# A change to a kernel

A Trainium2 kernel in raw Bass. Each change is traced through the code before it is run; then its result is given, and at the end why.

## The inputs

From the reference program:

~~~python
D_MODEL = 1024
BATCH = 1
SEQ = 256
DEPTH = 2
GRID_W = 64
CTX_LEN = 256
N_MIXERS = 3
NORM_EPS = 1e-6
CHUNK = 64
GLA_HEADS = 4
GLA_KEY = D_MODEL // 2
GLA_VAL = D_MODEL
GLA_DK = GLA_KEY // GLA_HEADS
GLA_DV = GLA_VAL // GLA_HEADS
GLA_RANK = 16
GLA_GATE_NORM = 16.0
GLA_IN = 2 * GLA_KEY + 2 * GLA_VAL + 2 * GLA_RANK
RW_HEAD = 64
RW_HEADS = D_MODEL // RW_HEAD
RW_DECAY_LORA = 64
RW_A_LORA = 64
RW_G_LORA = 160
RW_GN_EPS = 64e-5
MB_INNER = 2 * D_MODEL
MB_HEADDIM = 64
MB_HEADS = MB_INNER // MB_HEADDIM
MB_GROUPS = 4
MB_HPG = MB_HEADS // MB_GROUPS
MB_STATE = 128
MB_BC = MB_GROUPS * MB_STATE
MB_CONV_W = 5
MB_CONV_CH = MB_INNER + 2 * MB_BC
MB_IN = 2 * MB_INNER + 2 * MB_BC + 2 * MB_HEADS
D_FF = 2816
N_EXPERTS = 8
TOP_K = 2
D_FF_EXPERT = 3584
N_GLA = len(range(0, DEPTH, N_MIXERS))
N_RWKV = len(range(1, DEPTH, N_MIXERS))
N_MAMBA = len(range(2, DEPTH, N_MIXERS))
N_DENSE = len(range(0, DEPTH, 2))
N_MOE = len(range(1, DEPTH, 2))
~~~

The reference program's inputs, by name, type and shape:

~~~text
x: float32 [1, 256, 1024]
c: float32 [1, 1024]
ctx: float32 [1, 256, 1024]
c_ctx: float32 [1024]
mod_w: float32 [2, 1024, 6144]
mod_b: float32 [2, 6144]
norm_g: float32 [2, 4, 1024]
gla_w_in: float32 [1, 1024, 3104]
gla_w_g2: float32 [1, 2, 16, 512]
gla_b_g: float32 [1, 2, 512]
gla_norm_g: float32 [1, 256]
gla_w_out: float32 [1, 1024, 1024]
rw_mu: float32 [1, 6, 1024]
rw_w_rkv: float32 [1, 3, 1024, 1024]
rw_w_o: float32 [1, 1024, 1024]
rw_w0: float32 [1, 2, 1024]
rw_w1: float32 [1, 2, 1024, 64]
rw_w2: float32 [1, 2, 64, 1024]
rw_a0: float32 [1, 2, 1024]
rw_a1: float32 [1, 2, 1024, 64]
rw_a2: float32 [1, 2, 64, 1024]
rw_g1: float32 [1, 1024, 160]
rw_g2: float32 [1, 160, 1024]
rw_k_k: float32 [1, 1024]
rw_k_a: float32 [1, 1024]
rw_r_k: float32 [1, 16, 64]
rw_ln_g: float32 [1, 1024]
rw_ln_b: float32 [1, 1024]
mb_w_in: float32 [0, 1024, 5184]
mb_conv_w: float32 [0, 5, 3072]
mb_conv_b: float32 [0, 3072]
mb_dt_bias: float32 [0, 2, 32]
mb_a_log: float32 [0, 2, 32]
mb_d: float32 [0, 32]
mb_norm_g: float32 [0, 2048]
mb_w_out: float32 [0, 2048, 1024]
ff_w_gu: float32 [1, 1024, 5632]
ff_w_d: float32 [1, 2816, 1024]
moe_router: float32 [1, 1024, 8]
moe_w_gu: float32 [1, 8, 1024, 7168]
moe_w_d: float32 [1, 8, 3584, 1024]
~~~

## The kernel

This version passes the check below. Parts that the changes do not touch are left out, as marked.

~~~python
import concourse.bass as bass
from concourse import mybir
from contextlib import ExitStack
import itertools
import numpy as np
F32 = mybir.dt.float32
ALU = mybir.AluOpType
ACT = mybir.ActivationFunctionType
AX = mybir.AxisListType
P = 128
D = 1024
KT = D // P
SEG = 256
# ... lines 14 to 68 left out
NE, FE = 8, 3584
# ... lines 70 to 102 left out
def hybrid_backbone(nc, A, out):
    ctx = ExitStack()
    with ctx:
# ... lines 106 to 112 left out
        ring_arena = sb("ring_arena", RING * SLOT + ARENA)
# ... lines 114 to 118 left out
        ident = sb("ident", P)
        ones = sb("ones", P)
# ... lines 121 to 128 left out
        ps = [banks[:, 512 * i:512 * i + 512] for i in range(8)]
        def at(off, *dims):
            n = 1
            for d in dims:
                n *= d
            assert off + n <= ARENA, (off, n)
            v = arena[:, off:off + n]
            if len(dims) == 2:
                return v.rearrange("p (a b) -> p a b", a=dims[0])
            if len(dims) == 3:
                return v.rearrange("p (a b c) -> p a b c", a=dims[0], b=dims[1])
            return v
# ... lines 141 to 199 left out
        KAM = at(31968, HP)
        def by_pair(v):
            return v.rearrange("p (a b) -> p a b", a=HP)
        scan_tiles = [by_pair(arena[:, 18432 + 512 * n:18432 + 512 * n + 512]) for n in range(22) if not 8 <= n < 12]
        scan_tiles += [by_pair(ring[:, 512 * n:512 * n + 512]) for n in range(RING * SLOT // 512)]
        def double(n):
            return ring[:, 512 * n:512 * n + 1024].rearrange("p (a b) -> p a b", a=HP)
        WORK = []
        ring_tiles, arena_tiles = scan_tiles[18:], scan_tiles[:18]
        RING_NAMES = ("S", "SL", "TT6", "S5")
        ARENA_NAMES = ("Bt0", "Bt1", "Kt", "Lak", "Mrb", "Mrk", "W", "SA", "R")
        for d in range(2):
            WORK.append({name: double(8 * d + 2 * n) for n, name in enumerate(("AI0", "AI1", "Z0", "ZT"))})
            WORK[d].update(zip(RING_NAMES, ring_tiles[16 + d::2]))
            WORK[d].update(zip(ARENA_NAMES, arena_tiles[d::2]))
            WORK[d]["ST"] = X[:, :, CH * d:CH * d + CH]
        V_TOK = [by_pair(std[:, :]), by_pair(rstd[:, :])] + [X[:, :, CH * (2 + n):CH * (2 + n) + CH] for n in range(2)]
        U1 = sqn[:, :].rearrange("p (c a b) -> p c a b", c=SC, a=HP)
        E3 = [at(25088, SC, HP, CH), at(28416, SC, HP, CH)]
        GW2A, GW2B = at(4096, D), at(5120, D)
        HEAD_SUM = chunk_reset[:, 0:HP * 2 * HP].rearrange("p (a b) -> p a b", a=HP)
        HEAD_SPREAD = at(6144, HP, P)
        HEAD_STD, HEAD_RSTD = at(7168, SEG), at(7424, SEG)
        O3 = at(8192, KT, SEG)
        H3 = at(2048, KT, SEG)
        HTM = at(4096, 2, D)
        XG = at(6144, KT, CAP)
        HX = at(7040, FE // P, CAP)
        SX = at(10176, GT_N, CAP)
        YS = at(10960, D)
        HID_TM = at(10176, BLOCK)
        PG = at(11984, 2, CAP)
        PW = at(12208, 2, CAP)
        PWT = at(12432, SEG)
        YA = at(12688, 2, D)
        GAIN_ROW, GAIN_DIAG = [std[:, :], rstd[:, :]], at(7040, KT, P)
# ... lines 236 to 241 stand in the diff
        TRI = at(15216, NE, NE)
        SLOTS = at(15280, P)
        BEFORE = at(15408, P)
        MX = at(15536, 2)
        OT = at(2048, 2, D)
        OVER, BELOW, COUNT = (masks2[:, 16 * n:16 * n + MORE_PARTS] for n in range(3))
        EXPERT = masks2[:, 48:48 + MORE_PARTS].bitcast(mybir.dt.int32)
        COUNTS, SORT_KEY, RANK, ORDER, CAP_ROW, EXCESS, PLACE_ROW = (at(8704 + NE * n, NE) for n in range(7))
        SORT_GT, SORT_EQ, HOT, HOT_TMP = (at(8768 + NE * NE * n, NE, NE) for n in range(4))
        RK_SORTED, CMB_EXPERT = at(9024, 2, NE), at(9040, 2, NE)
        more_i = masks2[:, 64:64 + 2 * MORE_ITEMS + 1].bitcast(mybir.dt.int32)
        MORE_ON, MORE_PART = masks2[:, 96:96 + MORE_ITEMS], masks2[:, 112:112 + MORE_ITEMS]
        PICK = masks2[:, 128:128 + MORE_ITEMS * MORE_PARTS].rearrange("p (a b) -> p a b", a=MORE_ITEMS)
        def unit_places(w_o):
            places = [at(off, UNIT_SLOT) for off in (0, 17664, 19712, 25856, 27904)]
            places += [ring[:, SLOT * (c % RING):SLOT * (c % RING) + SLOT] for c in (w_o + 4, w_o + 5)]
            places += [at(29952, UNIT_SLOT)]
            places += [ring[:, SLOT * (c % RING):SLOT * (c % RING) + SLOT] for c in range(w_o, w_o + 4)]
            places += [at(off, UNIT_SLOT) for off in (21760, 23808, 2048)] + [sqn[:, :]]
            return places + [x_stream[:, UNIT_SLOT * i:UNIT_SLOT * i + UNIT_SLOT] for i in range(2)]
        AFTER_GATE, AFTER_W_O, AFTER_TURN, AFTER_RES = 7, 8, 14, 16
        def unit_number(n, kind, u):
            return UNITS * n + PLACE_IN_NEED[kind, u]
        def unit_view(kind, u, i):
            cols = 2 * GCOLS if kind == "gu" else 2 * D
            return unit_slots[i][:, 0:cols].rearrange("p (k n) -> p k n", k=2)
        def unit_slot(n, kind, u, first):
            return (unit_number(n, kind, u) if first else PLACE_IN_NEED[kind, u]) % UNIT_RING
        def unit_landed(n, kind, u, first):
            place = PLACE_IN_NEED[kind, u]
            if first:
                number = unit_number(n, kind, u)
                return 16 * (landed_before[number % UNIT_RING] + number // UNIT_RING + 1)
            per_item = len(range(place % UNIT_RING, UNITS, UNIT_RING))
            before = len(range(place % UNIT_RING, UNITS * NE, UNIT_RING)) - per_item * NE
            before += landed_before[place % UNIT_RING]
# ... lines 278 to 280 left out
        S = {n: sem(n) for n in (
            "x_in ctx_in x_norm vec_in small_in consts zeroed "
            "ff_mm x_t x_t_out vec_t vec_out csil csil_zero mod_mm mod_copy mod_sel mod_add mod_out "
            "sq_ready sq_used std_ready nt_ready h_ready post_done "
# ... lines 285 to 289 left out
            "h_tm h_tm_out rt_in logits ex_out sel pos route pg xg xg_out sil hid_tm hid_t hh pwt pwt_out yd_out sc sc_out res_t res_out gain_diag gain_mm gain_out fin_ss fin_ms fin_std unit_used "
# ... lines 291 to 342 left out
        def by_chunk(bank):
            return bank[:, 0:SEG].rearrange("p (c t) -> p c t", c=SC)
# ... lines 345 to 372 left out
        chunks, frees, first = [], [], {}
# ... lines 374 to 386 left out
        for name, col, r, at_pj, tiles in (("gla_v", 1024, 1, 13, 4), ("gla_r", 2048, 2, 33, 2)):
            for i, v in enumerate(cols256(w_in_gla[:, col:col + 1024], 4)):
                stream(f"{name}{i}", [v], "pj", at_pj + tiles * i, tiles)
                stream(f"mod{r}_{i}", mod_rounds(0, r)[2 * i:2 * i + 2], "mod_mm", 8 * r + 2 * i, 1)
# ... lines 391 to 397 left out
        for half in range(2):
            for i in range(10):
                stream(f"ff_d{half}_{i}", ffd_views[i:i + 1], "ffd", 10 * half + i, 1)
# ... lines 401 to 449 left out
        def _(sp):
# ... lines 451 to 491 left out
            def slot_given_up(i):
# ... lines 493 to 496 left out
                elif i == AFTER_TURN:
                    sp.wait_ge(S["h_tm"], 4)
# ... lines 499 to 525 left out
        def _(pool):
            g = nc.gpsimd
            n = [0]
            def link(ins):
                n[0] += 1
                ins.then_inc(S["p_chain"], 1)
                pool.wait_ge(S["p_chain"], n[0])
            g.memset(csil[0][:, :, :], 0.0).then_inc(S["csil_zero"], 1)
            link(g.memset(ident[:, :], 0.0))
            g.affine_select(out=ident[:, :], in_=ident[:, :], compare_op=ALU.not_equal, fill=1.0, base=0,
                            pattern=[[-1, P]], channel_multiplier=1).then_inc(S["consts"], 1)
            g.memset(ones[:, :], 1.0).then_inc(S["consts"], 1)
# ... lines 538 to 596 left out
                pool.wait_ge(dv_s[d], DVS.scanned(0))
            pool.dma_start(LG1[:, :, :], A["rw_g1"][0].rearrange("(k p) n -> p k n", p=P)).then_inc(S["rw_small"], 16)
            pool.wait_ge(S["sums"], 4 * SC)
            link(g.memset(HEAD_SUM[:, :, :], 1.0))
            for r in range(2):
                half = HEAD_SUM[CH * r:CH * r + CH, :, :]
                g.affine_select(out=half, in_=half, compare_op=ALU.is_equal, fill=0.0, base=-r,
                                pattern=[[-2, HP], [1, 2 * HP]], channel_multiplier=0).then_inc(S["head_sets"], 1)
            for d in range(2):
                pool.wait_ge(pe_s[d], all_scanned)
                pool.wait_ge(dv_s[d], DVS.scanned(1))
            pool.dma_start(GW2A[:, :], A["rw_g2"][0, 0:P, :]).then_inc(S["rw_small"], 16)
            pool.dma_start(GW2B[0:GRK - P, :], A["rw_g2"][0, P:GRK, :]).then_inc(S["rw_small"], 16)
            pool.dma_start(RT[:, :, :], A["moe_router"][0].rearrange("(k p) n -> p k n", p=P)).then_inc(S["rt_in"], 16)
            spread = HEAD_SPREAD[0:2 * HP, :, :].rearrange("p a (r c) -> p a r c", r=2)
            link(g.memset(HEAD_SPREAD[0:2 * HP, :, :], 1.0))
            g.affine_select(out=spread, in_=spread, compare_op=ALU.is_equal, fill=0.0, base=0,
                            pattern=[[-2, HP], [-1, 2], [0, CH]], channel_multiplier=1).then_inc(S["head_sets"], 1)
            pool.wait_ge(S["post_done"], 4 * KT)
            link(g.memset(TRI[:, :, :], 1.0))
            link(g.memset(BEFORE[:, :], 1.0))
            link(g.memset(YA[:, :, :], 0.0))
            link(g.memset(PWT[:, :], 0.0))
            g.affine_select(out=TRI[:, :, :], in_=TRI[:, :, :], compare_op=ALU.is_gt, fill=0.0, base=0,
                            pattern=[[1, NE], [-1, NE]], channel_multiplier=0).then_inc(S["consts"], 1)
            g.affine_select(out=BEFORE[:, :], in_=BEFORE[:, :], compare_op=ALU.is_gt, fill=0.0, base=0,
                            pattern=[[1, P]], channel_multiplier=-1).then_inc(S["consts"], 1)
            g.iota(SLOTS[:, :], pattern=[[1, P]], base=0, channel_multiplier=0, allow_small_or_imprecise_dtypes=True).then_inc(S["consts"], 1)
            for e in range(NE):
                g.memset(PLACE_ROW[:, e:e + 1], float(PLACES[e]))
                ins = g.memset(CAP_ROW[:, e:e + 1], float(CAPS[e]))
            ins.then_inc(S["consts"], 1)
        @block.tensor
        def _(pe):
            T = nc.tensor
            def stat(n, k, width, bank=7):
# ... lines 633 to 638 stand in the diff
            pe.wait_ge(S["consts"], 6)
            pe.wait_ge(S["vec_in"], 16 * sum(len(p) for p in PACKS))
            for n, pack in enumerate(PACKS):
                rows = sum(r for _, r in pack)
                T.transpose(ps[6][:, n * P:n * P + rows], packs[0:rows, n, :], ident[0:rows, 0:rows]).then_inc(S["vec_t"], 1)
            for name in ("ctx_in", "x_in"):
                pe.wait_ge(S[name], 16)
            def turn_x(k):
                if k >= 6:
                    pe.wait_ge(S["x_t_out"], k - 5)
                for t in range(4):
                    ins = T.transpose(ps[k % 6][:, t * P:t * P + P], x_tm[:, t, k * P:k * P + P], ident[:, :])
                ins.then_inc(S["x_t"], 1)
            def turn_x_hat(k):
                pe.wait_ge(S["x_norm"], 10)
                n = KT + k
                if n < KT + 6:
                    pe.wait_ge(S["x_t_out"], n - 5)
                else:
                    pe.wait_ge(S["nt_ready"], n - KT - 5)
                for t in range(4):
                    ins = T.transpose(ps[n % 6][:, t * P:t * P + P], x_hat[:, t, k * P:k * P + P], ident[:, :])
                ins.then_inc(S["x_t"], 1)
            def mod_step(r, k, bank):
                if r in (1, 2, 5):
                    cid = first[f"mod{r}_{k // 2}"] + k % 2
                else:
                    cid = first[f"mod4_{k}"] if r == 4 else first[f"mod{r}"] + k
                arrived(pe, cid)
                w = slot(cid, 4)
                for j in range(4):
                    ins = T.matmul(bank[32 * j:32 * j + 32, :], csil[0 if r < 3 else 1 if r == 3 else 2][:, k, :], w[:, j, :],
                                   start=(k == 0), stop=(k == KT - 1))
                ins.then_inc(S["mod_mm"], 1)
            def mod_select(r, bank):
                pe.wait_ge(S["mod_copy"], r + 1)
                pick = ident[:, :].rearrange("p (j b) -> p j b", b=32)[:, :, 0:2]
                for c in range(4):
                    ins = T.matmul(bank[:, 0:32].rearrange("p (j c s) -> p j c s", j=4, c=4)[:, :, c, :],
# ... lines 678 to 716 left out
            project(first["gla_k"], H, TOK, 2, first_k=lambda k: pe.wait_ge(S["h_ready"], k + 1))
# ... lines 718 to 731 left out
            def keys_by_token(d):
                pe.wait_ge(S["gla_prep_v"], 5 * d + 5)
                for t in range(4):
# ... lines 735 to 737 left out
                    for h in range(GH):
                        ins = T.transpose(ps[6 + n % 2][:, h * P:h * P + P], E[:, h, t * P:t * P + P], ident[:, :])
# ... lines 740 to 768 left out
            def head_sums(h):
                for vt in range(2):
                    pe.wait_ge(S["fn_sq"], 2 * h + vt + 1)
                    T.matmul(head_sum_bank(h)[:, :], ones[:, :], sq[:, vt * TOK:vt * TOK + TOK],
                             start=(vt == 0), stop=(vt == 1)).then_inc(S["fn_ss"], 1)
            for h in range(GH):
# ... lines 775 to 786 left out
                for vt in range(2):
                    for t in range(4):
                        T.matmul(ps[2 + vt][:, t * P:t * P + P], V[:, t, h * GDV + vt * P:h * GDV + vt * P + P],
                                 ATT[:, h % 2, t * P:t * P + P], start=(t == 0), stop=False, skip_group_check=True)
                for i in range(NCH):
# ... lines 792 to 804 left out
                    if i >= 1:
                        for d in range(2):
# ... lines 807 to 809 left out
                            for vt in range(2):
                                ins = T.matmul(ps[2 + vt][:, c * CH:c * CH + CH], ST[:, d, vt * P:vt * P + P],
                                               QD[d][:, h, c * CH:c * CH + CH], start=False,
                                               stop=(i == NCH - 1 and d == 1), skip_group_check=True)
# ... lines 814 to 829 left out
            def ff_product(name, q, bank, lhs, rhs, fresh, each=None):
                for k in range(4):
                    if each:
                        each(k)
                    ins = T.matmul(ff_bank(bank, q), lhs[:, k, :], rhs[:, k, :], start=(fresh and k == 0), stop=(k == 3),
                                   skip_group_check=True)
# ... lines 836 to 844 left out
            for q in range(FQ):
# ... lines 846 to 852 left out
                ff_product("p1", q, "b", quarter(q, 0, 0), H2[:, 0:4, 0:SEG], True,
                           None if q else lambda k: pe.wait_ge(S["h_ready"], KT + k + 1))
                ff_product("p2", q, "a", quarter(q, 0, 1), H2[:, 4:8, 0:SEG], True,
                           None if q else lambda k: pe.wait_ge(S["h_ready"], KT + k + 5))
# ... lines 857 to 873 left out
            for half in range(2):
                for i in range(last + 1):
                    cid = first[f"ff_d{half}_{i}"]
                    arrived(pe, cid)
                    w = slot(cid, 2)
                    for j in range(KT):
                        cols = slice(SEG * (j % 2), SEG * (j % 2) + SEG)
                        for k in range(2):
                            ins = T.matmul(ps[4 * half + j // 2][:, cols], w[:, k, j * P:j * P + P],
                                           HID[:, 2 * i + k, tok_cols(half)], start=(i == 0 and k == 0 and j % 2 == 0),
                                           stop=(i == last and k == 1), skip_group_check=True)
# ... lines 885 to 950 left out
            def heads(d, half, lhs, rhs, cross, first=True, last=True):
                bank = scan_banks(d, half)
                for p in range(HP):
                    for r in range(2):
                        x = rhs[rows[r], p, :]
                        ins = T.matmul(bank[rows[1 - r if cross and p >= HP // 2 else r], p, 0:x.shape[-1]],
                                       lhs[rows[r], p, :], x, start=first and p % (HP // 2) == 0, stop=last,
                                       skip_group_check=True)
# ... lines 959 to 1057 left out
            def gate(p):
                T.matmul(gate_bank(p), GW2A[:, p * P:p * P + P], G1[:, :], start=True, stop=False, skip_group_check=True)
                T.matmul(gate_bank(p), GW2B[0:GRK - P, p * P:p * P + P], G2, start=False, stop=True,
                         skip_group_check=True).then_inc(S["gate_mm"], 1)
# ... lines 1062 to 1064 left out
                pe.wait_ge(S["u_ready"], p + 1)
                T.matmul(in_chunks(bonus_bank(p)), HEAD_ONES[:, :], U1[:, :, p, :], start=True, stop=True).then_inc(S["b_mm"], 1)
            pe.wait_ge(S["head_sets"], 2)
            pe.wait_ge(S["mean_sub"], 2)
            for p in range(HP):
                pe.wait_ge(S["var_sq"], p + 1)
                T.matmul(ps[2][0:2 * HP, 0:SEG], HEAD_SUM[:, p, :], sq[:, SEG * (p % 4):SEG * (p % 4) + SEG],
                         start=(p == 0), stop=(p == HP - 1)).then_inc(S["var_mm"], 1)
            pe.wait_ge(S["rw_small"], 16 * 3)
            pe.wait_ge(S["mean_sub"], HP)
            pe.wait_ge(S["b_out"], HP)
            for p in range(6):
                if p == 4:
                    pe.wait_ge(S["var_std"], 1)
                gate(p)
            pe.wait_ge(S["head_sets"], 3)
            pe.wait_ge(S["var_rcp"], 1)
            for p in range(HP):
                T.matmul(spread_bank(p), HEAD_SPREAD[0:2 * HP, p, :], HEAD_RSTD[0:2 * HP, :], start=True,
                         stop=True).then_inc(S["spread"], 1)
            assert tile[0] % 6 == 3
            for i in range(4):
                arrived(pe, first["rw_o"] + i)
                w = slot(first["rw_o"] + i, KT)
                for j in range(2):
                    b = next_bank()
                    if 2 * i + j >= 2:
                        stat(7, 2 * i + j - 2, SEG)
                    for k in range(KT):
                        if i + j == 0:
                            pe.wait_ge(S["o_in"], k + 1)
                            if k == 2:
                                gate(6)
                                gate(7)
                        ins = T.matmul(by_chunk(b), w[:, k, j * P:j * P + P], YY[:, :, k, :],
                                       start=(k == 0), stop=(k == KT - 1))
                    ins.then_inc(S["pj"], 1)
# ... lines 1102 to 1107 stand in the diff
                for k in range(4 * (q % 2), 4 * (q % 2) + 4):
# ... lines 1109 to 1128 stand in the diff
            T.matmul(ps[5][:, NE:2 * NE], ones[:, :], SEL[:, 0, :], start=True, stop=False)
            T.matmul(ps[5][:, NE:2 * NE], BEFORE[:, :], SEL[:, 1, :], start=False, stop=True)
# ... lines 1131 to 1141 stand in the diff
                    pe.wait_ge(S["pwt_out"], n)
                    pe.wait_ge(S["sc_out"], 4 * n)
                else:
                    pe.wait_ge(S["sc_out"], 4 * n + q - 1)
                t, h = q // 2, q % 2
                rows = slots_at(h, cap)
                T.matmul(ps[4 + h][:, :], PWT[rows, t * P:t * P + P], YS[rows, 512 * h:512 * h + 512],
                         start=True, stop=True).then_inc(S["sc"], 1)
            def turned_products(half, kp, w):
                for kk in range(2):
                    for h in range(2):
                        ins = T.matmul(ps[2 * half][slots_at(h, CH), 0:BLOCK], XG[:, 2 * kp + kk, 0:CH],
                                       w[:, kk, BLOCK * h:BLOCK * h + BLOCK], start=(kp == 0 and kk == 0),
                                       stop=(kp == 3 and kk == 1), skip_group_check=True)
                return ins
            def turn_back(n, g):
                pe.wait_ge(S["hid_tm"], light_groups(n) + g + 1)
                tiles = list(turned_tiles())
                half = len(tiles) // 2
                for c, h, col, rows in [x for ab in zip(tiles[:half], tiles[half:]) for x in ab]:
                    ins = T.matmul(turned_at(c, h)[rows, :], HID_TM[slots_at(h, CH), col:col + rows.stop - rows.start],
                                   ident[slots_at(h, CH), slots_at(h, CH)], start=True, stop=True, skip_group_check=True)
                ins.then_inc(S["hid_t"], 1)
            def item(n, first, cap=CAP, cap_before=CAP):
                pe.wait_ge(S["pg"], 4 * n + 2)
                pe.wait_ge(S["pwt_out"], n)
                pe.wait_ge(S["sc_out"], 4 * n if first else 4 * n + 4)
                for q in range(2):
                    for k in range(4 * q, 4 * q + 4):
                        for t in range(2):
                            ins = T.matmul(ps[4 + q][:, (k % 4) * CAP:(k % 4) * CAP + cap], HTM[:, t, k * P:k * P + P],
                                           PG[:, t, 0:cap], start=(t == 0), stop=(t == 1))
# ... lines 1174 to 1182 stand in the diff
                        i = unit_slot(n, "wd", u, first)
                        pe.wait_ge(unit_in[i], unit_landed(n, "wd", u, first))
                        pe.wait_ge(S["hh"], 2 * GROUPS * n + 2 * g + 2)
                        w = unit_view("wd", u, i)
                        for k in range(2):
                            for h in range(2):
                                ins = T.matmul(ps[6 + h][slots_at(h, cap), :], HX[:, 2 * u + k, 0:cap], w[:, k, 512 * h:512 * h + 512],
                                               start=(u == 0 and k == 0), stop=(u == WD_UNITS - 1 and k == 1))
                        ins.then_inc(S["unit_used"], 1)
                for g in range(GROUPS):
                    for half in range(2):
                        if half and g:
                            down_units(g - 1)
                        pe.wait_ge(S["sil" if half == 0 else "hh"], 2 * GROUPS * n + 2 * g)
                        for kp in range(4):
                            u = 8 * g + 4 * half + kp
                            i = unit_slot(n, "gu", u, first)
                            pe.wait_ge(unit_in[i], unit_landed(n, "gu", u, first))
                            if g == 0 and half == 0 and kp % 2 == 0:
                                pe.wait_ge(S["xg_out"], 2 * n + kp // 2 + 1)
                            w = unit_view("gu", u, i)
                            if light:
                                ins = turned_products(half, kp, w)
                            for c, kk in [(c, kk) for c in range(0 if light else GT_N) for kk in range(2)]:
                                bank = ps[2 * half + c // 4]
                                for h in range(2):
                                    ins = T.matmul(bank[CH * h:CH * h + CH, (c % 4) * CAP:(c % 4) * CAP + cap],
                                                   w[:, kk, c * P + CH * h:c * P + CH * h + CH], XG[:, 2 * kp + kk, 0:cap],
                                                   start=(kp == 0 and kk == 0 and c % 4 == 0), stop=(kp == 3 and kk == 1),
                                                   skip_group_check=True)
                            ins.then_inc(S["unit_used"], 1)
                            if light and g and u % 8 == 0:
                                turn_back(n, g - 1)
                    if first:
                        scatter(n, g, cap_before)
                pe.wait_ge(S["sc_out"], 4 * n + 3)
                pe.wait_ge(S["pg"], 4 * n + 4)
                for t in range(2):
                    ins = T.transpose(ps[4][0:cap, t * P:t * P + P], PW[:, t, 0:cap], ident[:, :])
                    if cap == CH:
                        ins = T.matmul(ps[4][slots_at(1, cap), t * P:t * P + P], PW[:, t, 0:cap], ident[:, :],
                                       start=True, stop=True, skip_group_check=True)
# ... lines 1225 to 1236 left out
        def _(act):
            C = nc.scalar
            n_link = [0]
            def link(ins):
                n_link[0] += 1
                ins.then_inc(S["s_chain"], 1)
                act.wait_ge(S["s_chain"], n_link[0])
# ... lines 1244 to 1250 left out
            def root(n, width, bank=7):
                act.wait_ge(S["sq_used"], KT * n)
                C.activation(std[:, 0:width], ps[bank][:, 0:width], ACT.Sqrt, scale=1.0 / D, bias=EPS).then_inc(S["std_ready"], 1)
            def norm_stats(n, src, width, posts=None, bank=7):
# ... lines 1255 to 1258 left out
                root(n, width, bank)
            def modulate(m, dst, layer, sub, segs, src=None):
                for k in range(KT):
# ... lines 1262 to 1266 left out
                    ins.then_inc(S["h_ready"], 1)
# ... lines 1268 to 1277 left out
            for k in range(KT):
                act.wait_ge(S["x_t"], k + 1)
                C.copy(X[:, k, :], ps[k % 6][:, :]).then_inc(S["x_t_out"], 1)
# ... lines 1281 to 1325 left out
            for h in range(GH):
                act.wait_ge(S["sinter"], 2 * (NCH - 1) * (h + 1))
                for vt in range(2):
                    C.copy(Y1[:, 2 * h + vt, :], ps[2 + vt][:, :]).then_inc(S["y_out"], 1)
# ... lines 1330 to 1343 left out
            def ff_keep(n, q, after, reader):
# ... lines 1345 to 1347 left out
                C.copy(ff_kept(n, q), ff_bank("b", q)).then_inc(S["ff_sil"], 1)
# ... lines 1349 to 1352 left out
            act.wait_ge(S["h_ready"], 2 * KT)
# ... lines 1354 to 1366 left out
            def down_half(half, n):
                for b in range(4):
                    act.wait_ge(S["ffo"], 4 * half + b + 1)
                    C.copy(O2[half][:, 2 * b:2 * b + 2, :],
# ... lines 1371 to 1389 left out
            def segment(sg):
# ... lines 1391 to 1432 left out
                if sg:
# ... lines 1434 to 1437 left out
                    C.copy(mod_rows[5], ps[6][:, :]).then_inc(S["mod_copy"], 1)
# ... lines 1439 to 1442 left out
            def scan(lat, i):
                w = WORK
                g = SC * lat + i
                def level_out(l):
                    for d in range(2):
                        act.wait_ge(zv_s[d], ZVS.value(lat, i, f"S{l + 1}" if l < 4 else "S5b"))
                        half = slice(0 if l < 4 else CH, 2 * CH)
                        C.copy(w[d]["ZT"][:, :, half], scan_banks(d, 0)[:, :, half]).then_inc(za_s[d], 1)
                level_out(0)
                for d in range(2):
                    act.wait_ge(pe_s[d], PES.value(lat, i, "PK"))
                    C.copy(w[d]["Kt"], scan_banks(d, 1)[:, :, CH:2 * CH]).then_inc(ac_s[d], 1)
                level_out(1)
                if i < 2:
                    for d in range(2):
                        act.wait_ge(S["vt"], 4 * lat + 2 * i + d + 1)
                        C.copy(V_TOK[i if d == 0 else SC - 1 - i], scan_banks(d, 1)[:, :, 0:CH]).then_inc(S["vt_out"], 1)
# ... lines 1460 to 1469 left out
                for d in range(2):
                    act.wait_ge(pe_s[d], PES.value(lat, i, "SA"))
                    C.copy(w[d]["SA"], scan_banks(d, 1)[:, :, 0:CH]).then_inc(ac_s[d], 1)
                if i < SC - 1:
                    removal_turned(g + 1)
            def removal_turned(g):
                for d in range(2):
                    act.wait_ge(zv_s[d], ZVS.value(g // SC, g % SC, "Z0a"))
                    C.copy(WORK[d][f"Bt{g % 2}"], scan_banks(d, 0)[:, :, CH:2 * CH]).then_inc(bt_act[d], 1)
            def identities():
                for d in range(2):
                    C.copy(WORK[d]["AI0"][:, :, CH:2 * CH], EYES).then_inc(S["ident_a"], 1)
                for d in range(2):
                    C.copy(WORK[d]["Z0"][:, :, CH:2 * CH], EYES).then_inc(S["ident_z"], 1)
                for d in range(2):
                    C.activation(WORK[d]["S5"], EYES, ACT.Copy, scale=-1.0).then_inc(S["ident_z"], 1)
                for d in range(2):
                    C.copy(WORK[d]["AI1"][:, :, CH:2 * CH], EYES).then_inc(S["ident_z"], 1)
            for sg in range(2):
                segment(sg)
                identities()
                removal_turned(SC * sg)
                for i in range(SC):
                    scan(sg, i)
                for d in range(2):
                    act.wait_ge(dv_s[d], DVS.scanned(sg))
            for p in range(HP):
                act.wait_ge(S["mean_sub"], p + 1)
                act.wait_ge(S["b_mm"], HP)
                if p >= 4:
                    act.wait_ge(S["var_mm"], p - 3)
                C.activation(in_chunks(sq[:, SEG * (p % 4):SEG * (p % 4) + SEG]), pairs(YY, p), ACT.Square).then_inc(S["var_sq"], 1)
            act.wait_ge(S["var_mm"], HP)
            C.activation(HEAD_STD[0:2 * HP, :], ps[2][0:2 * HP, 0:SEG], ACT.Sqrt, scale=1.0 / CH, bias=64e-5).then_inc(S["var_std"], 1)
            for p in range(HP):
                act.wait_ge(S["b_out"], p + 1)
                col = VEC["rw_ln_b"] + p
                C.activation(pairs(VT, p), pairs(VT, p), ACT.Identity, bias=vecs[:, col:col + 1]).then_inc(S["ln_b"], 1)
            for k in range(KT):
                empty(O3[:, k, :], width=SEG)
                act.wait_ge(S["pj_out"], tile[0])
                square(7, k, O3[:, k, :], SEG)
            root(7, SEG)
            norm_stats(8, X[:, :, tok_cols(1)], SEG, 3 * KT)
            modulate(4, H3, 1, 1, (1,))
            for n in range(4):
                act.wait_ge(S["h_tm"], n + 1)
                C.copy(HTM[:, n // 2, 512 * (n % 2):512 * (n % 2) + 512], ps[6 + n % 2][:, :]).then_inc(S["h_tm_out"], 1)
            act.wait_ge(S["sel"], 1)
            C.activation(EXL[:, :, :], EXL[:, :, :], ACT.Exp).then_inc(S["ex_out"], 1)
            for q in range(4):
                t, h = q // 2, q % 2
# ... lines 1522 to 1530 stand in the diff
                    rows = slice(0, P) if whole else slots_at(h, CAPS[max(n - 1, 0)])
                    C.copy(YS[rows, 512 * h:512 * h + 512], ps[6 + h][rows, :]).then_inc(S["yd_out"], 1)
            def slots(bank, tiles, cap):
                return bank[:, 0:tiles * CAP].rearrange("p (a b) -> p a b", a=tiles)[:, :, 0:cap]
            def item(n, first, cap):
# ... lines 1536 to 1541 stand in the diff
                    if first and cap == CH:
                        C.activation(HID_TM, ps[0][:, 0:BLOCK], ACT.Silu).then_inc(S["sil"], 2)
                        continue
                    C.activation(SX[:, 0:4, 0:cap], slots(ps[0], 4, cap), ACT.Silu).then_inc(S["sil"], 1)
                    C.activation(SX[:, 4:7, 0:cap], slots(ps[1], 3, cap), ACT.Silu).then_inc(S["sil"], 1)
                act.wait_ge(S["pwt"], n + 1)
                rows = slice(0, P if cap == CH else cap)
                C.copy(PWT[rows, :], ps[4][rows, 0:SEG]).then_inc(S["pwt_out"], 1)
            for n in range(NE):
                down_out(n, False)
                item(n, True, CAPS[n])
            def more(x, n):
                down_out(n, True)
                item(n, False, CAP)
            items = second_items(act, more)
            down_out(items, True)
            for t in range(2):
                for h in range(2):
                    act.wait_ge(S["sc_out"], 4 * items + 2 * t + h + 1)
                    C.activation(ntmp[:, 512 * h:512 * h + 512], YA[:, t, 512 * h:512 * h + 512], ACT.Square,
                                 scale=D ** -0.5, accum_out=SS[:, t, h:h + 1]).then_inc(S["fin_ss"], 1)
                    act.wait_ge(S["fin_ss"], 2 * t + h + 1)
            for t in range(2):
                act.wait_ge(S["fin_ms"], t + 1)
                C.activation(FIN_STD[:, t:t + 1], MEAN_SQ[:, t:t + 1], ACT.Sqrt, bias=EPS).then_inc(S["fin_std"], 1)
        @block.vector
        def _(dve):
            Vv = nc.vector
            n_link = [0]
            def link(ins):
                n_link[0] += 1
                ins.then_inc(S["v_chain"], 1)
                dve.wait_ge(S["v_chain"], n_link[0])
            def get_rstd(n, width, ready="std_ready"):
                dve.wait_ge(S[ready], n)
                link(Vv.reciprocal(rstd[:, 0:width], std[:, 0:width]))
            def normalise(n, m, src, width):
                get_rstd(n, width)
                for k in range(KT):
                    if KT * m + k >= 2:
                        dve.wait_ge(S["h_ready"], KT * m + k - 1)
# ... lines 1583 to 1607 left out
            def mod_copy(r, bank):
                dve.wait_ge(S["mod_mm"], KT * (r + 1))
                Vv.tensor_copy(mod_rows[r], bank[:, :]).then_inc(S["mod_copy"], 1)
            def add_bias(r, bank):
                dve.wait_ge(S["mod_sel"], r + 1)
                b = VEC["mod_b"] + 16 * r
                Vv.tensor_tensor(mods[:, 32 * r:32 * r + 32].rearrange("p (j s) -> p j s", s=2),
                                 bank[:, 0:32].rearrange("p (j s) -> p j s", s=2),
# ... lines 1616 to 1631 left out
            for n in range(3):
                rows = sum(r for _, r in PACKS[n])
# ... lines 1634 to 1752 left out
            def summed(name, q, i, j, bank, kept, after, keep_name):
                dve.wait_ge(S["ff_mm"], FF_PE[after, q])
                dve.wait_ge(S["ff_sil"], FF_ACT[keep_name, q])
                signed(name, q, ff_out(HID if q % 2 else SIL, q, i, j), ff_bank(bank, q), ff_kept(kept, q), ALU.add)
# ... lines 1757 to 1763 left out
            dve.wait_ge(S["h_ready"], 2 * KT)
# ... lines 1765 to 1819 left out
            def segment(sg):
                if sg == 0:
                    normalise(4, 2, X[:, :, tok_cols(0)], SEG)
                dve.wait_ge(S["h_ready"], KT * (3 + sg))
# ... lines 1824 to 1944 left out
                Vv.tensor_tensor(w["S"], src, over(LM[l][d]), ALU.mult).then_inc(zv_s[d], 1)
# ... lines 1946 to 2014 left out
                if sg:
                    fronts(1)
                dve.wait_ge(S["pj_out"], PROJ_END[sg])
                dve.wait_ge(S["keys_b"], 4 * (sg + 1))
                if sg:
                    for d in range(2):
                        reading(d, SC)
                if sg:
                    for p in range(HP):
                        u, k = U1[:, :, p, :], VEC["rw_r_k"] + p
                        Vv.scalar_tensor_tensor(u, u, vecs[:, k:k + 1], RR[:, :, p, :], ALU.mult, ALU.mult).then_inc(S["u_ready"], 1)
                start(SC * sg)
                if sg:
                    link(Vv.memset(YY[:, :, :, :], 0.0))
                for i in range(SC):
                    scan(sg, i)
            for d in range(2):
                dve.wait_ge(dv_s[d], DVS.scanned(1))
            for p in range(HP):
                dve.wait_ge(S["mean_mm"], 2 * (p // 2) + 2)
                Vv.scalar_tensor_tensor(YY[:, :, p, :], in_chunks(mean_bank(p)), -1.0 / CH, YY[:, :, p, :],
                                        ALU.mult, ALU.add).then_inc(S["mean_sub"], 1)
            for p in range(HP):
                dve.wait_ge(S["b_mm"], 2 * (p // 2) + 2)
                Vv.tensor_tensor(VT[:, :, p, :], VT[:, :, p, :], in_chunks(bonus_bank(p)), ALU.mult).then_inc(S["b_out"], 1)
            dve.wait_ge(S["var_std"], 1)
            Vv.reciprocal(HEAD_RSTD[0:2 * HP, :], HEAD_STD[0:2 * HP, :]).then_inc(S["var_rcp"], 1)
            for p in range(HP):
                y, gc = YY[:, :, p, :], VEC["rw_ln_g"] + p
                dve.wait_ge(S["spread"], 2 * (p // 2) + 2)
                link(Vv.scalar_tensor_tensor(y, y, vecs[:, gc:gc + 1], in_chunks(spread_bank(p)), ALU.mult, ALU.mult))
                dve.wait_ge(S["ln_b"], p + 1)
                link(Vv.tensor_tensor(y, y, VT[:, :, p, :], ALU.add))
                dve.wait_ge(S["gate_mm"], 2 * (p // 2) + 2)
                Vv.tensor_tensor(y, y, in_chunks(gate_bank(p)), ALU.mult).then_inc(S["o_in"], 1)
            post(7, O3, SEG, 1, 0, (1,))
            normalise(8, 4, X[:, :, tok_cols(1)], SEG)
# ... lines 2052 to 2059 stand in the diff
                link(Vv.tensor_tensor(GT[:, t, :, :], other, mine, ALU.is_gt))
                link(Vv.tensor_tensor(EQ[:, t, :, :], other, mine, ALU.is_equal))
                link(Vv.tensor_tensor(EQ[:, t, :, :], EQ[:, t, :, :], TRI[:, :, :], ALU.mult))
                link(Vv.tensor_tensor(GT[:, t, :, :], GT[:, t, :, :], EQ[:, t, :, :], ALU.add))
                link(Vv.reduce_sum(SEL[:, t, :], GT[:, t, :, :], axis=AX.X))
                link(Vv.reduce_max(MX[:, t:t + 1], LOG[:, t, :], axis=AX.X))
            for t in range(2):
                ins = Vv.tensor_scalar(EXL[:, t, :], LOG[:, t, :], MX[:, t:t + 1], None, ALU.subtract)
            ins.then_inc(S["sel"], 1)
            Vv.tensor_scalar(SEL[:, :, :], SEL[:, :, :], 1.5, None, ALU.is_lt).then_inc(S["sel"], 1)
            dve.wait_ge(S["pos"], 1)
            link(Vv.scalar_tensor_tensor(RK0[:, :, :], ps[5][:, 0:2 * NE].rearrange("p (a b) -> p a b", a=2), 1.0,
                                         SEL[:, :, :], ALU.add, ALU.mult))
            link(Vv.tensor_scalar(RK[:, :, 0:1], RK0[:, :, 0:1], -1.0, None, ALU.add))
            link(Vv.tensor_copy(COUNTS, ps[5][:, 2 * NE:3 * NE]))
            def gather_slots(pos, cap):
                for t in range(2):
                    Vv.tensor_scalar(PG[:, t, 0:cap], SLOTS[:, 0:cap], pos[t], None, ALU.is_equal).then_inc(S["pg"], 1)
            def scatter_slots(pos, wt, cap):
                for t in range(2):
                    Vv.tensor_scalar(PW[:, t, 0:cap], SLOTS[:, 0:cap], pos[t], wt[t], ALU.is_equal, ALU.mult).then_inc(S["pg"], 1)
            def slots_of(pos, wt, cap):
                gather_slots(pos, cap)
                scatter_slots(pos, wt, cap)
            gather_slots([RK[:, t, 0:1] for t in range(2)], CAPS[0])
            dve.wait_ge(S["ex_out"], 1)
            link(Vv.tensor_tensor(EXL[:, :, :], SEL[:, :, :], EXL[:, :, :], ALU.mult))
            link(Vv.reduce_sum(MX[:, :], EXL[:, :, :], axis=AX.X))
            link(Vv.reciprocal(MX[:, :], MX[:, :]))
            link(Vv.tensor_tensor(CMB_EXPERT[:, :, :], EXL[:, :, :], MX[:, :].unsqueeze(2).to_broadcast([P, 2, NE]), ALU.mult))
            scatter_slots([RK[:, t, 0:1] for t in range(2)], [CMB_EXPERT[:, t, 0:1] for t in range(2)], CAPS[0])
            by_rank, by_expert = PLACE_ROW.unsqueeze(2).to_broadcast([P, NE, NE]), SLOTS[:, 0:NE].unsqueeze(1).to_broadcast([P, NE, NE])
            def sorted_by_rank(dst, v):
                link(Vv.tensor_tensor(HOT_TMP, HOT, v, ALU.mult))
                link(Vv.reduce_sum(dst, HOT_TMP, axis=AX.X))
            link(Vv.tensor_copy(SORT_KEY, COUNTS))
            link(Vv.memset(SORT_KEY[:, 0:1], 2.0 * SEG))
# ... lines 2097 to 2177 left out
            dve.wait_ge(S["gain_out"], 2)
            dve.wait_ge(S["res_out"], 4)
            def gained(q):
                cols = slice(512 * (q % 2), 512 * (q % 2) + 512)
                dve.wait_ge(S["sc_out"], 4 * items + q + 1)
                link(Vv.tensor_tensor(HTM[:, q // 2, cols], YA[:, q // 2, cols], GAIN_ROW[q % 2], ALU.mult))
# ... lines 2184 to 2225 left out
~~~

## The check

Each version is built for the chip and then run in the instruction-level simulator with its race detector on. The run must end, and the outputs must be finite and agree with the reference within bounds. A version can fail by a data race, a semaphore race, a deadlock, NaN or inf, wrong values, a read of memory that it has not written, or a refusal by the build. The simulator fills memory that was never written with NaN and refuses most reads of bytes that still belong to an earlier tile.

## Change 1, to the kernel above

~~~diff
--- before.py
+++ after.py
@@ -236,6 +236,7 @@
         X_TM = at(15600, 2, 4, SEG)
         SS, MEAN_SQ, FIN_STD, FIN_RSTD = at(15552, 2, 2), at(15560, 2), at(15568, 2), at(15576, 2)
         RT = at(14736, KT, NE)
+        LOG_T = at(9472, SEG)[0:NE, :]
         LOG, SEL, EXL, RK0 = (at(14800 + 16 * n, 2, NE) for n in range(4))
         CMB, RK = (at(14864 + 16 * PARTS * n, 2, PARTS * NE) for n in range(2))
         GT, EQ = at(14960, 2, NE, NE), at(15088, 2, NE, NE)
@@ -633,6 +634,9 @@
                 pe.wait_ge(S["sq_ready"], KT * (n - 1) + k + 1)
                 T.matmul(ps[bank][:, 0:width], ones[:, :], sq[:, (k % 2) * TOK:(k % 2) * TOK + width],
                          start=(k == 0), stop=(k == KT - 1)).then_inc(S["sq_used"], 1)
+            def spin(bank, n):
+                for _ in range(n):
+                    T.matmul(bank[:, 0:P], ident[:, :], ident[:, :], start=True, stop=True, skip_group_check=True)
             def norm_stats(n, width):
                 for k in range(KT):
                     stat(n, k, width)
@@ -1102,6 +1106,7 @@
             stat(7, 6, SEG)
             stat(7, 7, SEG)
             pe.wait_ge(S["pj_out"], tile[0])
+            spin(ps[0], 12)
             norm_stats(8, SEG)
             pe.wait_ge(S["post_done"], 4 * KT)
             for q in range(4):
@@ -1109,20 +1114,27 @@
                     ins = T.transpose(ps[q][:, (k % 4) * P:(k % 4) * P + P],
                                       X[:, k, SEG + q // 2 * P:SEG + q // 2 * P + P], ident[:, :])
                 ins.then_inc(S["res_t"], 1)
-            pe.wait_ge(S["h_ready"], 5 * KT)
+            def turn_tokens(t, k):
+                return T.transpose(ps[6 + k // 4][:, (k % 4) * P:(k % 4) * P + P], H3[:, k, t * P:t * P + P], ident[:, :])
+            spin(ps[5], 7)
             pe.wait_ge(S["consts"], 10)
             pe.wait_ge(S["rt_in"], 16)
+            for k in range(KT):
+                pe.wait_ge(S["h_ready"], 4 * KT + k + 1)
+                ins = T.matmul(ps[4][0:NE, 0:SEG], RT[:, k, :], H3[:, k, :], start=(k == 0), stop=(k == KT - 1))
+                if k == KT - 1:
+                    ins.then_inc(S["logits"], 1)
+                ins = turn_tokens(0, k)
+                if k % 4 == 3:
+                    ins.then_inc(S["h_tm"], 1)
+            pe.wait_ge(S["logits"], 2)
             for t in range(2):
-                for k in range(KT):
-                    ins = T.matmul(ps[4][:, t * NE:t * NE + NE], H3[:, k, t * P:t * P + P], RT[:, k, :],
-                                   start=(k == 0), stop=(k == KT - 1))
+                ins = T.transpose(ps[5][:, t * NE:t * NE + NE], LOG_T[:, t * P:t * P + P], ident[0:NE, 0:NE])
             ins.then_inc(S["logits"], 1)
-            for q in range(4):
-                if q >= 2:
-                    pe.wait_ge(S["h_tm_out"], q - 1)
-                for k in range(4 * (q % 2), 4 * (q % 2) + 4):
-                    ins = T.transpose(ps[6 + q % 2][:, (k % 4) * P:(k % 4) * P + P],
-                                      H3[:, k, q // 2 * P:q // 2 * P + P], ident[:, :])
+            for half in range(2):
+                pe.wait_ge(S["h_tm_out"], half + 1)
+                for k in range(4 * half, 4 * half + 4):
+                    ins = turn_tokens(1, k)
                 ins.then_inc(S["h_tm"], 1)
             pe.wait_ge(S["sel"], 2)
             T.matmul(ps[5][:, 0:NE], BEFORE[:, :], SEL[:, 0, :], start=True, stop=True)
@@ -1131,11 +1143,12 @@
             for t in range(2):
                 ins = T.matmul(ps[5][:, 2 * NE:3 * NE], ones[:, :], SEL[:, t, :], start=(t == 0), stop=(t == 1))
             ins.then_inc(S["pos"], 1)
-            pe.wait_ge(S["gain_diag"], 1)
-            for h in range(2):
-                pe.wait_ge(S["h_tm_out"], h + 3)
-                T.matmul(ps[6 + h][:, :], ones[:, :], GAIN_DIAG[:, 4 * h:4 * h + 4, :],
-                         start=True, stop=True).then_inc(S["gain_mm"], 1)
+            def gain_row():
+                pe.wait_ge(S["gain_diag"], 1)
+                pe.wait_ge(S["yd_out"], 2)
+                for h in range(2):
+                    T.matmul(ps[6 + h][:, :], ones[:, :], GAIN_DIAG[:, 4 * h:4 * h + 4, :],
+                             start=True, stop=True).then_inc(S["gain_mm"], 1)
             def scatter(n, q, cap):
                 if q < 2:
                     pe.wait_ge(S["yd_out"], 2 * n + 2)
@@ -1174,9 +1187,11 @@
                     ins.then_inc(S["xg"], 1)
                 light = first and cap == CH
                 if first and n == 0:
+                    gain_row()
                     pe.wait_ge(S["res_out"], 4)
-                    pe.wait_ge(S["gain_out"], 2)
                 def down_units(g):
+                    if first and n == 0 and g == 0:
+                        pe.wait_ge(S["gain_out"], 2)
                     if light and g == GROUPS - 1:
                         turn_back(n, g)
                     for u in GROUP_DOWN[g]:
@@ -1522,9 +1537,6 @@
                 act.wait_ge(S["res_t"], q + 1)
                 C.copy(X_TM[:, t, 2 * h:2 * h + 2, :],
                        ps[q][:, :].rearrange("p (k c) -> p k c", k=2)).then_inc(S["res_out"], 1)
-            for h in range(2):
-                act.wait_ge(S["gain_mm"], h + 1)
-                C.copy(GAIN_ROW[h], ps[6 + h][:, :]).then_inc(S["gain_out"], 1)
             def down_out(n, whole):
                 act.wait_ge(S["unit_used"], UNITS * n)
                 for h in range(2):
@@ -1536,6 +1548,9 @@
                 for q in range(2):
                     act.wait_ge(S["xg"], 2 * n + q + 1)
                     C.copy(XG[:, 4 * q:4 * q + 4, 0:cap], slots(ps[4 + q], 4, cap)).then_inc(S["xg_out"], 1)
+                for h in range(2 if first and n == 0 else 0):
+                    act.wait_ge(S["gain_mm"], h + 1)
+                    C.copy(GAIN_ROW[h], ps[6 + h][:, :]).then_inc(S["gain_out"], 1)
                 for g in range(GROUPS):
                     act.wait_ge(S["unit_used"], unit_done(n, "gu", 8 * g + 3))
                     act.wait_ge(S["hh"], 2 * GROUPS * n + 2 * g)
@@ -2052,8 +2067,10 @@
             Vv.tensor_tensor(GAIN_DIAG[:, :, :], ident[:, :].unsqueeze(1).to_broadcast([P, KT, P]),
                              gain[:, 112:128:2].unsqueeze(2).to_broadcast([P, KT, P]), ALU.mult).then_inc(S["gain_diag"], 1)
             dve.wait_ge(S["logits"], 1)
+            Vv.tensor_copy(LOG_T, ps[4][0:NE, 0:SEG]).then_inc(S["logits"], 1)
+            dve.wait_ge(S["logits"], 3)
             dve.wait_ge(S["consts"], 10)
-            link(Vv.tensor_copy(LOG[:, :, :], ps[4][:, 0:2 * NE].rearrange("p (a b) -> p a b", a=2)))
+            link(Vv.tensor_copy(LOG[:, :, :], ps[5][:, 0:2 * NE].rearrange("p (a b) -> p a b", a=2)))
             for t in range(2):
                 mine = LOG[:, t, :].unsqueeze(2).to_broadcast([P, NE, NE])
                 other = LOG[:, t, :].unsqueeze(1).to_broadcast([P, NE, NE])
~~~

### Trace

1. The diff, hunk by hunk.
 - Adds `LOG_T = at(9472, SEG)[0:NE, :]`: arena columns 9472 to 9728, partitions 0 to 7.
 - Adds `spin(bank, n)`: PE matmuls into columns 0:128 of a bank.
 - `spin(ps[0], 12)` goes in before `norm_stats(8, SEG)`.
 - `spin(ps[5], 7)` goes in. Router logits now go to `ps[4][0:NE, 0:SEG]` and are turned from `LOG_T` into ps[5]. The t=0 token turns interleave with them, and the t=1 turns follow under `h_tm_out`. `logits` now reaches 3.
 - The gain matmuls become `gain_row()`. Their waits `h_tm_out` 3 and 4 go away and `yd_out` 2 comes in.
 - `gain_row()` is called in item 0 after `xg`. The `gain_out` wait moves to `down_units(0)`.
 - ACT: the gain copies move behind the `xg` copies of item 0.
 - DVE: copies ps[4] to `LOG_T`, waits `logits` 3, and reads LOG from ps[5].

2. `LOG_T` memory. O3 is 8192 to 10240, so it overlaps. Is O3 dead? ACT's squares of O3 precede `root(7, SEG)`, and DVE's `post(7, O3, ...)` precedes `normalise(8, ...)` and the copy in DVE order. HX starts at 7040 and ends at 10176 (28 x 112), so it overlaps too, but it is filled only after item 0's products. The sort scratch runs from 8704 to 9056. The named unit places do not touch 9472. This closes.

3. `spin(ps[0], 12)`. Could ACT or DVE still read bank 0? The line in front is `pe.wait_ge(S["pj_out"], tile[0])`, so every projection bank has been emptied. The gate and spread banks were read before `o_in`, which the projections needed. The residual turns into ps[0] follow on PE, whose matmuls complete in order. The second spin, in ps[5], stands behind the same `pj_out` wait. The operand `ident` is complete. Closed.

4. Logits. Shapes: lhsT `RT[:, k, :]` is [128, 8], rhs `H3[:, k, :]` is [128, 256], and the output is [8, 256] fp32, 1 KiB, inside one bank. At k=0 the wait is `h_ready` 33, at k=4 it is 37, and at k=7 it is 40, the old 5*KT. The interleaved transposes start groups in banks 6 and 7 only. The Trainium skill's PSUM page says a starting matmul clears written bits only in its own bank and quadrants, so bank 4 keeps accumulating. Does ps[7] still hold the norm statistics when k=4 writes it? ACT's root reads it before `std_ready`, and `h_ready` 33 comes after that. Closed.

5. Semaphore `logits`. PE makes it 1 at k=7. DVE waits 1 and its `LOG_T` copy makes it 2. PE waits 2, turns [8,128] twice into `ps[5]` columns 0:8 and 8:16, and makes it 3. DVE waits 3. Each increment is ordered behind the one before, so no threshold can be met by another one. The DVE read of ps[5] precedes `sel` 2, for which PE waits before writing ps[5] again. Values are unchanged: the turned logits have tokens on partitions and experts in columns, as before. Closed.

6. Token turns. PE's `h_tm` is 1 after k=3, 2 after k=7, then 3 and 4. ACT's n=0 empties ps[6] to `HTM[:, 0, 0:512]` and n=1 empties ps[7]. PE waits `h_tm_out` 1 before rewriting ps[6] and 2 before rewriting ps[7]. ACT's n=2 and n=3 then write `HTM[:, 1, 0:512]` and `HTM[:, 1, 512:1024]`, raising `h_tm_out` to 3 and 4. SP's refill at 2048 waits `h_tm` 4, and all H3 reads lie before that. The bank reuse is sound.

7. `gain_row` banks. ACT's `down_out(0, False)` waits `unit_used` 0 and reads ps[6] and ps[7], now holding the t=1 turns, which are finite. `yd_out` becomes 2. PE then writes the gain rows, and ACT copies them after `gain_mm` 1 and 2. `down_units(0)` waits `gain_out` 2 before overwriting. GAIN_DIAG (7040 to 8064) is under HX, but PE reads it before the item's unit products, and HX waits for those. No cycle: ACT reaches `down_out(0)` without any gain wait. YS then meets PWT, which is zero at item 0. Closed.

8. The removed waits. The old loop had `pe.wait_ge(S["h_tm_out"], h + 3)`, values 3 and 4. It protected ps[6] and ps[7], but it also stood before item 0 in PE order. What does item 0 read? `HTM[:, t, k * P:k * P + P]` for t=0 and t=1, as the stationary operand of its gather matmuls. The highest `h_tm_out` PE waits for is now 2, which covers `HTM[:, 0, :]` only. Is `HTM[:, 1, :]` ordered by something else?

9. Item 0's waits in front of that read are `pg` 2, `pwt_out` 0 and `sc_out` 0. The last two are already true. `pg` 2 comes from DVE's `gather_slots`. Its predecessors on DVE are the wait `pos` 1, the rank work, `logits` 3 and `consts` 10. `dve.wait_ge(S["ex_out"], 1)`, which would bring in ACT's position after its four copies, stands after `gather_slots`. `pos` comes from PE itself after `sel` 2, and `sel` comes from DVE with no ACT wait beyond the modulation. So `pg` 2 carries nothing of ACT's n=2 and n=3 copies.

10. Does another PE wait catch it? `gain_row()` waits `yd_out` 2, which does imply all four ACT copies, but it is called after the `xg` increments, behind the HTM reads. `res_out` 4 is later too. The first `scatter` wait is later still. The body of `item` is printed without a gap up to there. The calls of `item` lie in lines 1225 to 1236, which are left out, and nothing printed gives a wait there.

11. Concrete schedule. PE issues the last t=1 turn (`h_tm` 4). ACT may be held at n=2 or n=3. DVE meanwhile finishes ranking, PE makes `pos`, and DVE makes `pg` 2. PE's item 0, k=0, t=1 reads `HTM[:, 1, 0:128]` with no semaphore after ACT's n=2 write. The overview page of the Trainium skill says the engines run in parallel and synchronise only through semaphores. The ranking chain is long, so in time the copies likely land first and values would be right, but the pair is unordered and the race detector looks at order.

12. Weighing. The memory of `LOG_T`, the spins, the `logits` count and the bank reuse for the gain rows all close. The lost `h_tm_out` 3 and 4 leaves ACT's writes of `HTM[:, 1, :]` and PE's reads in item 0 without an order on every schedule. The forecast is a data race in SBUF on HTM, with the unseen call lines as the only reserve.

Verdict before the run: it fails with a data race (chance of passing: 12 in 100).

### Result

The version failed with a data race.

~~~text
RaceCondition: Single-core race (core 0)
READ(ring_arena) without proper synchronization with prior op WRITE(ring_arena) which is Activation instruction #721, but this READ is only synchronized with Activation instructions through #720.
Prior Instruction I-17771 : ACT TensorCopy wait:S[h_tm]>=3 out=[dt.float32@ring_arena_set+17408:[[44288, 128], [1, 512]]] in=[dt.float32@banks_set+3072:[[4096, 128], [1, 512]]]  update:S[h_tm_out]++1
Current Instruction I-10940 :  PE Matmult out=[dt.float32@banks_set+2048:[[4096, 128], [1, 64]]] in=[dt.float32@ring_arena_set+24384:[[44288, 128], [1, 64]], dt.float32@ring_arena_set+17408:[[44288, 128], [1, 128]]] start_tensor_calc=False stop_tensor_calc=True tile_size=(128, 128) tile_position=(0, 0) 
~~~

## Trying a fix

Steps 8 to 11 found this. The prior write is ACT #721, the `h_tm` 3 copy from ps[6] into `HTM[:, 1, 0:512]` at 17408; the current PE read is the gather's t=1 matmul into ps[4]. Both lost counts return in one wait, `h_tm_out` 4, before any item.

~~~diff
--- before.py
+++ after.py
@@ -1144,4 +1144,5 @@
                 ins = T.matmul(ps[5][:, 2 * NE:3 * NE], ones[:, :], SEL[:, t, :], start=(t == 0), stop=(t == 1))
             ins.then_inc(S["pos"], 1)
+            pe.wait_ge(S["h_tm_out"], 4)
             def gain_row():
                 pe.wait_ge(S["gain_diag"], 1)
~~~

Reaching `h_tm_out` 4 needs all four ACT copies, so both halves of `HTM[:, 1, :]` are written before item 0 reads them. Those copies need only `h_tm` 4, which PE raises earlier, so no cycle arises. The gain rows still start after `yd_out` 2, and `gain_out` 2 still guards `down_units(0)`. The remaining risk is a fault that the race hid, such as a left-out reader of the moved gain rows; the printed waits show none. Chance of passing: 90 in 100.

The patched version passed the check.

The pass confirms that `h_tm_out` 4 ahead of item 0 orders all four `HTM` copies before the gathers; the patched version was not run on a chip. It cures the fault and keeps the whole change. It orders slightly more than the reads need: the q=0 gathers read only the first 512 columns of each half, so count 3 would cover them, with 4 needed before q=1. No hunk of the change was tested alone.

## Why change 1 failed

The deciding rule, from the overview page of the Trainium skill, is that engines synchronise only through semaphores. Before the change, `pe.wait_ge(S["h_tm_out"], h + 3)` in the gain loop stood in front of item 0: written to free two PSUM banks, it also ordered the SBUF copies made from them. A chip has the same missing order and could gather stale `HTM`; how often is not run.

The trace in hindsight. Steps 8 to 10 decided it, and the message confirms the pair they name. Step 10 left open whether the unprinted calls of `item` hold a wait; the result settles that none orders this pair. Step 3 rests partly on the unprinted gate and spread bank choices. The patched version keeps the spins, `LOG_T`, the `logits` count and the gain-row placement, and the check accepts them together. The trace named no second fault, and none showed once the race was gone.

To carry over. When a block is moved later on an engine's queue, list every wait inside it and ask which later reads and writes on that queue it also ordered: a wait written to free a PSUM bank may be the only order for the SBUF copy made from that bank.
